# A change to a kernel

A Trainium2 kernel in raw Bass. Each change is traced through the code before it is run; then its result is given, and at the end why.

## The inputs

From the reference program:

~~~python
D_MODEL = 1024
BATCH = 1
SEQ = 1024
DEPTH = 2
SSM_WIDTH = D_MODEL // 2
SSM_GROUP = 16
SSM_GROUPS = SSM_WIDTH // SSM_GROUP
SSM_STATE = 64
DT_MIN = 1e-3
DT_MAX = 1e-1
N_HEADS = 8
QK_NOPE = 64
QK_ROPE = 32
QK_DIM = QK_NOPE + QK_ROPE
V_DIM = 64
Q_LORA = 256
KV_LORA = 128
ROPE_BASE = 10000.0
Q_BLOCK = 128
D_FF = -(-8 * D_MODEL // (3 * 256)) * 256
N_MOD = 6
EPS = 1e-6
IN_SIZES = (SSM_WIDTH, Q_LORA, KV_LORA, QK_ROPE, D_MODEL, D_MODEL)
IN_COLS = SSM_WIDTH + Q_LORA + KV_LORA + QK_ROPE + 2 * D_MODEL
kernel_name = "hybrid_s5_mla_adaln_trunk"
~~~

The reference program's inputs, by name, type and shape:

~~~text
x: float32 [1, 1024, 1024]
c: float32 [1, 1024]
positions: int32 [1, 1024]
w_ada: float32 [2, 1024, 6144]
b_ada: float32 [2, 6144]
norm1_g: float32 [2, 1024]
w_in: float32 [2, 1024, 2976]
ssm_a_re: float32 [2, 32, 64]
ssm_a_im: float32 [2, 32, 64]
ssm_log_dt: float32 [2, 32]
ssm_b_re: float32 [2, 32, 64, 16]
ssm_b_im: float32 [2, 32, 64, 16]
ssm_c_re: float32 [2, 32, 16, 64]
ssm_c_im: float32 [2, 32, 16, 64]
ssm_d: float32 [2, 512]
w_glu: float32 [2, 512, 512]
b_glu: float32 [2, 512]
w_a_out: float32 [2, 512, 1024]
q_norm_g: float32 [2, 256]
w_uq: float32 [2, 256, 768]
kv_norm_g: float32 [2, 128]
w_uk: float32 [2, 128, 512]
w_uv: float32 [2, 128, 512]
w_b_out: float32 [2, 512, 1024]
w_out: float32 [2, 1024, 1024]
norm2_g: float32 [2, 1024]
w_gate: float32 [2, 1024, 2816]
w_up: float32 [2, 1024, 2816]
w_down: float32 [2, 2816, 1024]
final_g: float32 [1024]
~~~

## The kernel

This version passes the check below. Parts that the changes do not touch are left out, as marked.

~~~python
from contextlib import ExitStack
import math
import numpy as np
import concourse.bass as bass
from concourse import mybir
from concourse.alu_op_type import AluOpType as ALU
ACT = mybir.ActivationFunctionType
F32 = mybir.dt.float32
F32R = mybir.dt.float32r
BF16 = mybir.dt.bfloat16
I32 = mybir.dt.int32
P = 128
# ... lines 13 to 21 left out
SSM_GROUP, SSM_STATE = 16, 64
DVE_CONSTS = 6
S_MAG, S_MAG8, S_AD, S_AD8, S_DT, S_K, S_T1, S_T2, S_NR, S_DEN, S_CR, S_CI, S_SCI = range(6, 19)
# ... lines 25 to 27 left out
    def __init__(self, sem, per_layer, before=0):
        self.sem, self.per_layer, self.before = sem, per_layer, before
    def at(self, l, n):
        return l * self.per_layer + (n + self.before)
# ... lines 32 to 50 left out
    for first, v in ((ROW_B_ADA, b_ada), (ROW_N1, norm1_g), (ROW_N2, norm2_g), (ROW_BGLU, b_glu), (ROW_QN, q_norm_g),
                     (ROW_KVN, kv_norm_g), (ROW_C, c), (ROW_FG, final_g[None])):
# ... lines 53 to 67 left out
def trunk(nc, x, c, positions, pos_q, row_consts, state_space, rope_const, w_first, w_ada, w_in, w_glu, w_a_out, w_uq, w_uk, w_uv,
# ... lines 69 to 71 left out
    KT = D // P
    TT = SEQ // P
    HALF = SEQ // 2
    SSM = w_glu.shape[1]
    G, N_STATE, M = SSM // SSM_GROUP, SSM_STATE, SSM_GROUP
    CH = 8
    NC = SEQ // CH
    Q_LORA, KV_LORA = w_uq.shape[1], w_uk.shape[1]
    HEADS = w_uk.shape[2] // QK_NOPE
    PAIRS = HEADS // 2
# ... lines 82 to 85 left out
    assert CH * M == P and FT % 2 == 0 and CHUNKS % 2 == 1
    U_U = 0
    U_GATE = 4
    U_CKV, U_CQ, U_KR = 20, 21, 23
# ... lines 90 to 95 stand in the diff
    U_OUT = 42
    U_FFN = 50
    UNITS = U_FFN + 3 * FT
# ... lines 99 to 101 left out
    u_dram = nc.dram_tensor("u_scratch", (P, G, CH, M), F32, kind="Internal").ap()
    y_dram = nc.dram_tensor("y_scratch", (4, P, SEQ), F32, kind="Internal").ap()
# ... lines 104 to 108 left out
    with ctx:
# ... lines 110 to 118 left out
        ident = sb("ident", [P, P])
# ... lines 120 to 136 left out
        tk = sb("tk", [P, SEQ])
# ... lines 138 to 143 left out
        d_t, ldt = (s5p[:, 4 * G * M + n * G:4 * G * M + (n + 1) * G] for n in (2, 3))
# ... lines 145 to 153 left out
        k_hi = sb("k_hi", [P, 2, SEQ], F32R)
        place(128)
        latn_lo = sb("latn_lo", [P, 3, SEQ], F32R)
        k_lo = sb("k_lo", [P, 2, SEQ], F32R)
# ... lines 158 to 162 left out
        uc = sb("uc", [P, G, CH, M])
        place(96)
        lat = sb("lat", [P, 3, SEQ])
        lat_sq = sb("lat_sq", [P, 3, SEQ])
        lat_rb = sb("lat_rb", [P, 2, SEQ])
        place(108)
        kr_t = sb("kr_t", [P, 2, SEQ])
# ... lines 170 to 190 left out
        o_hi = sb("o_hi", [P, PAIRS, SEQ], F32R)
        o_lo = sb("o_lo", [P, PAIRS, SEQ], F32R)
# ... lines 193 to 195 left out
        c_n = sb("c_n", [P, G, M])
        pw_s = sb("pw_s", [P, 2, G, CH + 1])
        sm = sb("sm", [P, 20, G])
# ... lines 199 to 203 left out
        ub = sb("ub", [P, 2, 4, P])
# ... lines 205 to 223 left out
        yt_q = sb("yt_q", [P, SEQ])
# ... lines 225 to 234 left out
        yg_hi = sb("yg_hi", [P, 4, SEQ], F32R)
        place(128)
        yg_lo = sb("yg_lo", [P, 4, SEQ], F32R)
# ... lines 238 to 262 left out
        half = sb("half", [P, SEQ])
# ... lines 264 to 271 left out
        ps = ctx.enter_context(nc.psum_tensor("ps", [P, 8, 512], F32))
        def pair(b, lo=0, hi=P):
            return ps[lo:hi, b:b + 2, :].rearrange("p a b -> p (a b)")
        credits = []
        def count(name, per_layer, before=0, credit=0):
            counter = Count(ctx.enter_context(nc.semaphore(name)), per_layer, before + credit)
            if credit:
                credits.append((counter, credit))
            return counter
# ... lines 281 to 283 left out
        w_lo_done = count("w_lo_done", UNITS, credit=1)
        unit_used = count("unit_used", UNITS, credit=1)
# ... lines 286 to 314 left out
        z_act = count("z_act", 8 + 2 * KT)
        tables_ready = count("tables_ready", 0)
        tables_stored = count("tables_stored", 48)
# ... lines 318 to 324 stand in the diff
        mod_ready = count("mod_ready", 6, 2)
# ... lines 326 to 334 left out
        lat_hi_done = count("lat_hi_done", 3)
# ... lines 336 to 342 stand in the diff
        k_hi_done = count("k_hi_done", 4 * PAIRS)
        q_hi_done = count("q_hi_done", 4 * PAIRS)
        q_ready = count("q_ready", 4 * PAIRS)
# ... lines 346 to 360 left out
        o_ready = count("o_ready", 2 * PAIRS)
        s5_loaded = count("s5_loaded", 16)
        s5_pe = count("s5_pe", 8, -1, credit=2)
# ... lines 364 to 370 stand in the diff
        toe_col_done = count("toe_col_done", 8)
        toe_mm = count("toe_mm", 8, credit=2)
        toe_ready = count("toe_ready", 8, credit=1)
        v12_mm = count("v12_mm", 8)
        rot_step = count("rot_step", 18 * 8, credit=1)
        y_gelu = count("y_gelu", 8, credit=1)
        yt_mm = count("yt_mm", 8)
        yt_ev = count("yt_ev", 8)
# ... lines 379 to 381 left out
        glu_sig = count("glu_sig", 4)
        glu_mul = count("glu_mul", 4, credit=1)
        yg_hi_done = count("yg_hi_done", 4)
        yg_ready = count("yg_ready", 4)
        gl_loaded = count("gl_loaded", 32 * KT)
        mg_free = count("mg_free", KT, credit=2)
# ... lines 388 to 400 left out
        def wait(eng, counter, l, n):
            if counter.at(l, n) > 0:
                eng.wait_ge(counter.sem, counter.at(l, n))
        def apart(eng):
            eng.sem_inc(waited.sem, 1)
# ... lines 406 to 408 left out
        def unit_ready(eng, l, n, q=0):
            eng.wait_ge(w_lo_done.sem, w_lo_done.at(l, n + 1) + 2 * q)
# ... lines 411 to 419 left out
        PLAIN = [(lambda t: t, lambda t: t)]
# ... lines 421 to 430 left out
        def split_hi(act, l, n, q=0, pieces=PLAIN):
            s = n % 2
            act.wait_ge(raw_loaded[s].sem, raw_loaded[s].at(l, 32 * (n // 2 + 1)) + 32 * q)
            if l or n:
                act.wait_ge(unit_used.sem, unit_used.at(l, n - 1) + 2 * q)
            for dst, src in pieces:
                last = act.activation(dst(whi[:, s, :]), src(raw[:, s, :]), ACT.Copy)
            last.then_inc(w_hi_done.sem, 1)
        def split_lo(pool, l, n, q=0, pieces=PLAIN):
            s = n % 2
            pool.wait_ge(w_hi_done.sem, w_hi_done.at(l, n + 1) + 2 * q)
            for dst, src in pieces:
                last = pool.tensor_tensor(dst(wlo[:, s, :]), src(raw[:, s, :]), dst(whi[:, s, :].bitcast(F32)),
                                          ALU.subtract)
            last.then_inc(w_lo_done.sem, 1)
        def load_unit(sp, l, n, parts, q=0):
            s = n % 2
            if l or n:
                sp.wait_ge(w_lo_done.sem, w_lo_done.at(l, n - 1) + 2 * q)
# ... lines 450 to 452 left out
        def products(pe, outs, w_h, w_l, xs, first, last):
            for o, (x_h, _) in zip(outs, xs):
                pe.matmul(o, w_h, x_h, start=first, stop=False)
            for o, (_, x_l) in zip(outs, xs):
                pe.matmul(o, w_h, x_l, start=False, stop=False)
# ... lines 458 to 472 stand in the diff
            if step < 0 or step >= STEPS:
# ... lines 474 to 489 left out
        def tile_products(pe, s, bank, hi, lo, kts, n_cols=P, col=0, first=True, last=True):
            kts = list(kts)
            view_h = whi[:, s, :].rearrange("p (k n) -> p k n", n=n_cols)
            view_l = wlo[:, s, :].rearrange("p (k n) -> p k n", n=n_cols)
            for wk, xk in kts:
                end = products(pe, [ps[:, bank, :], ps[:, bank + 1, :]], view_h[:, wk, col:col + P],
                               view_l[:, wk, col:col + P], halves(hi, lo, xk),
                               first and wk == kts[0][0], last and wk == kts[-1][0])
            return end
# ... lines 499 to 503 left out
        def _(sp):
# ... lines 505 to 528 left out
            for l in range(DEPTH):
# ... lines 530 to 545 left out
                for side, table in enumerate((tq, tk)):
                    sp.dma_start(rope_dram[side], table[:, :]).then_inc(tables_stored.sem, 16)
                sp.wait_ge(c_stored.sem, 16)
                wait(sp, sq_mm, l, 2)
# ... lines 550 to 561 stand in the diff
                        m, k = n // KT + 2, n % KT
                        load_ada(l, m, k, ada_used.at(l, n - 1))
# ... lines 564 to 571 left out
                for t in range(2 * KT + 4):
                    if t < 2 * KT:
                        gate_unit(U_GATE + t, t)
                    else:
# ... lines 576 to 582 stand in the diff
                sp.dma_start(mask[:, :, :], mask_dram).then_inc(tables_loaded.sem, 16)
                wait(sp, yt_stored, l, 64)
                apart(sp)
                for side, table in enumerate((tq, tk)):
# ... lines 587 to 594 left out
                def glu_units():
                    for a in range(2):
# ... lines 597 to 608 stand in the diff
                        wait(sp, o_norm, l, n - 1)
                        apart(sp)
# ... lines 611 to 616 stand in the diff
                    if i:
                        row_scales(i - 1, 1)
# ... lines 619 to 622 left out
                    else:
                        wait(sp, side_mm, l, 10 * PAIRS)
                        apart(sp)
                        wait(sp, q_ready, l, 4 * PAIRS)
                        apart(sp)
# ... lines 628 to 634 stand in the diff
                    load_unit(sp, l, U_MERGE + t, [(dst[:, 0:4, :], w_a_out[l][:, col].rearrange("(k p) n -> p k n", p=P)),
                                                   (dst[:, 4:8, :], w_b_out[l][:, col].rearrange("(k p) n -> p k n", p=P))])
                def out_unit(t):
                    load_unit(sp, l, U_OUT + t, tile_unit(t, w_out[l], slice(t * P, (t + 1) * P)))
# ... lines 639 to 645 left out
                    return [(raw[:, n % 2, k * 4 * P:(k + 1) * 4 * P], src[k]) for k in range(2)]
# ... lines 647 to 652 stand in the diff
                    wait(sp, side, l, 16 * KT)
                    apart(sp)
                for t in range(KT):
                    wait(sp, mg_free, l, t)
# ... lines 657 to 663 left out
                for t in range(KT):
# ... lines 665 to 668 left out
                    if t == 0:
                        wait(sp, unit_used, l, U_OUT)
# ... lines 671 to 675 left out
                def chunk_units(cc, q, tile, after_first=None):
                    n = U_FFN + 4 + 6 * cc
                    for a in range(2):
                        for w_i, w in enumerate((w_gate, w_up)):
                            first = tile + 2 + 2 * cc + a
# ... lines 681 to 684 left out
                    for d in range(2):
                        first = tile + 2 * cc
# ... lines 687 to 708 left out
        def _(pool):
            pool.memset(ident[:, :], 0.0).then_inc(pool_const.sem, 1)
# ... lines 711 to 725 left out
            for t in range(2):
                split_lo(pool, 0, U_U + t)
# ... lines 728 to 734 stand in the diff
                        return v[:, grp, :].unsqueeze(2).broadcast_to([P, 4, CH, M])
# ... lines 736 to 750 left out
                    def outputs():
                        (re, im), (nre, sim) = ((t[:, 0], t[:, 1]) for t in (abar_powers, pw_s))
                        step[0] += 6 if step[0] == 9 * b else 0
# ... lines 754 to 760 stand in the diff
                for b in range(8):
                    inputs, outputs = matrices(b)
# ... lines 763 to 769 stand in the diff
                split_lo(pool, l, U_KR, 0, KR)
                split_lo(pool, l, U_HEAD, 0, HEAD)
                split_lo(pool, l, U_HEAD + 1, 0, HEAD)
                wait(pool, w_lo_done, l, U_HEAD + 2)
# ... lines 774 to 780 stand in the diff
                    wait(pool, q_hi_done, l, n + 1)
                    pool.tensor_tensor(q_lo[:, head, half_cols(t)], q_f[:, half_cols(t)],
                                       q_hi[:, head, half_cols(t)].bitcast(F32), ALU.subtract).then_inc(q_ready.sem, 1)
# ... lines 784 to 788 left out
                def head_lo(i, head):
                    rows, n = slice(64 * head, 64 * head + 64), 2 * i + head
                    wait(pool, o_hi_done, l, n + 1)
                    pool.tensor_tensor(o_lo[rows, i, :], o_un[rows, :], o_hi[rows, i, :].bitcast(F32), ALU.subtract)\
# ... lines 793 to 808 stand in the diff
                        if i + 1 < PAIRS:
                            split_lo(pool, l, U_HEAD + 2 * (i + 1) + u, 0, HEAD)
                        else:
                            split_lo(pool, l, U_GLU + u)
# ... lines 813 to 818 left out
                    if i + 1 < PAIRS:
                        for t in range(2):
                            query_lo(QE, i + 1, t)
                        wait(pool, q_ready, l, 4 * i + 6)
# ... lines 823 to 826 left out
                    if i:
# ... lines 828 to 841 stand in the diff
                    split_lo(pool, l, U_OUT + n + 2)
# ... lines 843 to 866 left out
        def _(pe):
# ... lines 868 to 875 left out
            def mean_squares(l, o):
                occ, half = divmod(o, 2)
# ... lines 878 to 892 left out
            for l in range(DEPTH):
# ... lines 894 to 916 left out
                for k in range(U_FIRST):
                    wait(pe, h_ready, l, h_number(1, k) + 1)
                    last = u_products(k, range(4, CH))
                    if k % 2:
                        last.then_inc(unit_used.sem, 1)
                for k in range(U_FIRST, KT):
                    wait(pe, h_ready, l, h_number(1, k) + 1)
                    last = u_products(k, U_STEPS)
                    if k % 2:
                        last.then_inc(unit_used.sem, 1)
                def batch_transposes(b):
# ... lines 928 to 931 left out
                    if b >= 3 and b % 2:
                        wait(pe, yt_ev, l, b - 1)
                    for side in range(2):
                        for g in range(4):
                            src = (be, m_v2)[side][:, j, g, :, :]
# ... lines 937 to 943 stand in the diff
                    last.then_inc(s5_tr.sem, 1)
                def batch_states(b):
# ... lines 946 to 951 left out
# ... lines 952 to 958 stand in the diff
                    for jj in range(CH):
                        lo = (CH - 1 - jj) * M
                        last = pe.matmul(ps[:, 6, jj * 4 * M:(jj + 1) * 4 * M], shift[:, lo:lo + P],
                                         toe_col[:, :, :].rearrange("p g m -> p (g m)"), start=True, stop=True)
                    last.then_inc(toe_mm.sem, 1)
                def batch_outputs(b):
                    j = b % 2
                    wait(pe, mat_step, l, 9 * b + 9)
                    wait(pe, toe_ready, l, b + 1)
                    wait(pe, rot_step, l, 18 * b + 18)
                    wait(pe, y_gelu, l, b)
# ... lines 970 to 990 left out
                def half_unit(u, b, half):
                    end = tile_products(pe, u % 2, b, h_hi, h_lo, [(k, k) for k in range(4 * half, 4 * half + 4)],
                                        first=(half == 0), last=(half == 1))
                    if half:
                        end[1].then_inc(unit_used.sem, 1)
                for t in range(2 * KT):
                    unit_ready(pe, l, U_GATE + t)
                    wait(pe, z_act, l, 2 * t + 2 if t < 2 else 7 + t)
                    for half in range(2):
                        half_unit(U_GATE + t, 2 * (t % 2), half)
                        if t == 1 and half == 0:
                            wait(pe, z_act, l, 8)
                        s5_part(2 * t + half)
# ... lines 1004 to 1010 stand in the diff
# ... lines 1011 to 1025 left out
                wait(pe, z_act, l, 7 + 2 * KT)
                latent_unit(U_CKV)
                wait(pe, z_act, l, 8 + 2 * KT)
# ... lines 1029 to 1041 stand in the diff
                    unit_ready(pe, l, u)
                    w_h, w_l = whi[:, u % 2, :], wlo[:, u % 2, :]
                    for k in range(2):
                        end = products(pe, [ps[:, bank, :]], w_h[:, k * P:(k + 1) * P], w_l[:, k * P:(k + 1) * P],
                                       [halves(latn_hi, latn_lo, k)[t]], k == 0, k == 1)
                    end[0].then_inc(side_mm.sem, 1)
# ... lines 1048 to 1051 left out
                def values(i, t, bank):
                    s = (U_HEAD + 2 * i + 1) % 2
                    unit_ready(pe, l, U_HEAD + 2 * i + 1)
                    for a in range(4):
                        tok = slice((4 * t + a) * P, (4 * t + a + 1) * P)
                        o = ps[:, bank, a * P:(a + 1) * P]
                        pe.matmul(o, latn_hi[:, 2, tok], whi[:, s, 256:384], start=True, stop=False)
                        pe.matmul(o, latn_hi[:, 2, tok], wlo[:, s, 256:384], start=False, stop=False)
                        last = pe.matmul(o, latn_lo[:, 2, tok], whi[:, s, 256:384], start=False, stop=True)
                    last.then_inc(side_mm.sem, 1)
                def scores(step):
                    i, g = divmod(step, 2 * TT)
                    head = g // TT
                    q = slice((g % TT) * P, (g % TT + 1) * P)
                    b = 2 * (step % 2)
                    if g % TT == 0:
# ... lines 1068 to 1074 stand in the diff
                        kk = half_cols(t)
                        first = pe.matmul(ps[:, b + t, :], q_hi[:, head, q], k_hi[:, head, kk], start=True, stop=False)
                        if g == 6:
                            first.then_inc(unit_used.sem, 1)
                        pe.matmul(ps[:, b + t, :], q_hi[:, head, q], k_lo[:, head, kk], start=False, stop=False)
                        last = pe.matmul(ps[:, b + t, :], q_lo[:, head, q], k_hi[:, head, kk], start=False, stop=True)
                    last.then_inc(s_mm.sem, 1)
# ... lines 1082 to 1088 stand in the diff
                        for k in range(4):
# ... lines 1090 to 1093 left out
                def outputs(n, part):
                    i, m = divmod(n // 2, 4)
                    head = m // 2
                    if n % TT == 0:
                        wait(pe, side_out, l, 10 * i + 7 + part)
# ... lines 1099 to 1112 left out
                for t in range(2):
# ... lines 1114 to 1123 stand in the diff
                    if step < STEPS:
# ... lines 1125 to 1128 left out
                    if side:
                        kind, i, t = side
                        wait(pe, side_out, l, side_number(*side))
# ... lines 1132 to 1140 left out
                for a in range(2):
                    unit_ready(pe, l, U_GLU + a)
                    for kts in (Y_ORDER[:2], Y_ORDER[2:]) if a == 0 else (Y_ORDER,):
                        if a == 0:
                            wait(pe, y_ready, l, 2 if kts[0] == 0 else 4)
                        for nn in range(2):
                            if 2 * a + nn == 3:
                                wait(pe, o_sum, l, 4 * PAIRS)
                            for k in kts:
# ... lines 1150 to 1166 stand in the diff
                    for k in range(KT):
                        if n == 0:
                            wait(pe, mg_ready, l, KT if k == KT - 1 else KT - 1)
                        end = tile_products(pe, n % 2, 2 * (n % 2), mg_hi, mg_lo, [(k, k)],
                                            first=(k == 0), last=(k == KT - 1))
                    end[1].then_inc(unit_used.sem, 1)
# ... lines 1173 to 1180 left out
                last_out(KT - 2, 1, range(KT)).then_inc(unit_used.sem, 1)
# ... lines 1182 to 1184 left out
                last_out(KT - 1, 1, range(4, KT)).then_inc(unit_used.sem, 1)
                def up_products(n, q, c_static, c_reg, tiles=(0, 1)):
                    for a in tiles:
                        for w_i in range(2):
# ... lines 1189 to 1197 left out
                            end = tile_products(pe, u % 2, b, h_hi, h_lo, [(k, k) for k in range(KT)])
# ... lines 1199 to 1270 left out
        def _(act):
            def copy(dst, src):
                return act.activation(dst, src, ACT.Copy)
# ... lines 1274 to 1313 left out
            for l in range(DEPTH):
# ... lines 1315 to 1319 left out
                for o, k in H_ORDER[5:]:
                    hidden_hi(l, o, k)
                    if (o, k) == (0, 5):
# ... lines 1323 to 1333 stand in the diff
                    if n < CH - 1:
                        wait(act, u_mm, l, n + 1)
                    else:
# ... lines 1337 to 1348 stand in the diff
                def batch_column(b):
                    wait(act, toe_col_mm, l, b + 1)
                    copy(toe_col[:, :, :], ps[:, 6, 0:4 * M].rearrange("p (g m) -> p g m", g=4))\
# ... lines 1352 to 1357 stand in the diff
                                   ps[:, 7, :].rearrange("p (g j m) -> p j g m", g=4, m=M),
                                   ACT.Gelu_apprx_tanh).then_inc(y_gelu.sem, 1)
                def channel_rows(q):
                    for s in range(2):
                        wait(act, yt_mm, l, 2 * q + s + 1)
                        if q and s == 0:
# ... lines 1364 to 1370 stand in the diff
                        if part == 0:
# ... lines 1372 to 1378 left out
                for t in range(2 * KT):
# ... lines 1380 to 1382 left out
                    wait(act, unit_used, l, U_GATE + t + 1)
                    if t >= 2:
                        wait(act, gst_spilled[t % 2], l, 16 * (t // 2))
                    act.activation(gst[:, t % 2, :], pair(2 * (t % 2)), ACT.Sigmoid).then_inc(z_act.sem, 1)
                    wait(act, z_act, l, 9 + t)
                    act.dma_start(gate_dram[t], gst[:, t % 2, :]).then_inc(gst_spilled[t % 2].sem, 16)
                    s5_part(2 * t + 1)
# ... lines 1390 to 1397 stand in the diff
                    act.activation(std[:, side, :], ps[:, 2 * side, 0:TT], ACT.Sqrt, bias=eps_col[:, :])\
                        .then_inc(lat_std.sem, 1)
                def latent_scale(side):
                    wait(act, lat_rb_mm, l, side + 1)
                    copy(lat_rb[:, side, :], pair(2 * side)).then_inc(lat_rb_ready.sem, 1)
                def latent_hi(n):
                    wait(act, lat_t, l, n + 1)
                    copy(latn_hi[:, LATENT_ORDER[n], :], lat[:, LATENT_ORDER[n], :]).then_inc(lat_hi_done.sem, 1)
# ... lines 1406 to 1432 left out
                def value_hi(i, t, bank):
                    wait(act, side_mm, l, side_number(VS, i, t) + 1)
                    copy(v_st[:, 4 * t:4 * t + 4, 0::3, :], ps[:, bank, :].rearrange("p (k a n) -> p k a n", k=4, a=2))\
                        .then_inc(v_hi_done.sem, 1)
                def head_part(M):
# ... lines 1438 to 1440 left out
                    if i and m % 2 == 0:
                        wait(act, o_ready, l, 2 * (i - 1) + head + 1)
                    wait(act, pv_mm, l, 2 * (M + 1))
                    copy(o_un[rows, half_cols(m % 2)], ps[rest, 6, :]).then_inc(o_part.sem, 1)
                def head_hi(i, head):
                    rows = slice(64 * head, 64 * head + 64)
                    wait(act, o_norm, l, 2 * i + head + 1)
                    copy(o_hi[rows, i, :], o_un[rows, :]).then_inc(o_hi_done.sem, 1)
# ... lines 1449 to 1451 left out
                    key_hi(KE, 0, t, 2 + t)
# ... lines 1453 to 1459 stand in the diff
                    if step >= 8 and step % 4 == 0:
# ... lines 1461 to 1467 left out
                    if 2 <= step < STEPS + 2:
                        T = step - 2
# ... lines 1470 to 1593 left out
        def _(dve):
            def lo_of(out, value, hi):
                return dve.tensor_tensor(out, value, hi.bitcast(F32), ALU.subtract)
# ... lines 1597 to 1695 left out
            for l in range(DEPTH):
# ... lines 1697 to 1777 left out
                s5(dve.memset(pq[:, :, :, 0:1], 0.0), False)
# ... lines 1779 to 1787 stand in the diff
                        return powers[:, side, 2, grp, 0:8].unsqueeze(3).broadcast_to([P, 4, 8, 16])
# ... lines 1789 to 1802 left out
                def states(b):
# ... lines 1804 to 1807 left out
                                              .rearrange("p (g c) -> p g c", g=4), ALU.mult), side == 1)
# ... lines 1809 to 1815 stand in the diff
                    for side in range(2):
                        rot(dve.tensor_tensor(pq[:, side, :, 1:], rot_b[:, side, :, 0:NC - 1], g_sb[:, :, 0:NC - 1],
# ... lines 1818 to 1827 stand in the diff
                def rot(inst, linked=True):
# ... lines 1829 to 1860 left out
                def latent_lo(n):
                    a = LATENT_ORDER[n]
                    wait(dve, lat_hi_done, l, n + 1)
                    lo_of(latn_lo[:, a, :], lat[:, a, :], latn_hi[:, a, :]).then_inc(lat_ready.sem, 1)
# ... lines 1865 to 1870 left out
                latent_lo(1)
# ... lines 1872 to 1879 stand in the diff
                def query_rotated(kind, i, t, bank):
                    n = query_number(kind, i, t)
                    wait(dve, side_mm, l, side_number(kind, i, t) + 1)
                    if n >= 2:
                        wait(dve, q_ready, l, n - 1)
                    dve.tensor_tensor(q_f[:, half_cols(t)], ps[:, bank, :], tq[:, half_cols(t)], ALU.mult)\
                        .then_inc(side_out.sem, 1)
                def key_lo(kind, i, t, bank):
                    head = 1 if kind == KO else 0
                    wait(dve, k_hi_done, l, key_number(kind, i, t) + 1)
                    lo_of(k_lo[0:64, head, half_cols(t)], ps[64 * head:64 * head + 64, bank, :],
                          k_hi[0:64, head, half_cols(t)]).then_inc(side_out.sem, 1)
                def value_lo(i, t, bank):
                    wait(dve, v_hi_done, l, 2 * i + t + 1)
                    lo_of(v_st[:, 4 * t:4 * t + 4, 1:3, :], ps[:, bank, :].rearrange("p (k a n) -> p k a n", k=4, a=2),
                          v_st[:, 4 * t:4 * t + 4, 0::3, :]).then_inc(side_out.sem, 1)
                def head_sum(M):
                    i, m = divmod(M, 4)
                    rows, cols_ = slice(64 * (m // 2), 64 * (m // 2) + 64), half_cols(m % 2)
                    wait(dve, o_part, l, M + 1)
# ... lines 1900 to 1906 left out
                for t in range(2):
                    query_rotated(QE, 0, t, t)
# ... lines 1909 to 1917 stand in the diff
                        head_sum((step - 8) // 4)
# ... lines 1919 to 1926 left out
                    if 2 <= step < STEPS + 2:
                        T = step - 2
                        for t in range(2):
                            wait(dve, pt_hi_done, l, 2 * T + t + 1)
                            at = (slice(None), T // 2 % 2, slice(4 * t, 4 * t + 4), slice((T % 2) * P, (T % 2 + 1) * P))
# ... lines 1932 to 2103 left out
~~~

## The check

Each version is built for the chip and then run in the instruction-level simulator with its race detector on. The run must end, and the outputs must be finite and agree with the reference within bounds. A version can fail by a data race, a semaphore race, a deadlock, NaN or inf, wrong values, a read of memory that it has not written, or a refusal by the build. The simulator fills memory that was never written with NaN and refuses most reads of bytes that still belong to an earlier tile.

## Change 1, to the kernel above

~~~diff
--- before.py
+++ after.py
@@ -90,6 +90,7 @@
     LATENTS = ((2,), (0, 1))
     LATENT_ORDER = (2, 0, 1)
     Y_ORDER = (0, 2, 1, 3)
+    LATENT_BANK = (0, 2, 6, 4)
     U_HEAD = 24
     U_GLU = 32
     U_MERGE = 34
@@ -318,7 +319,8 @@
         tables_loaded = count("tables_loaded", 48)
         yt_stored = count("yt_stored", 64)
         yt_loaded = count("yt_loaded", 64)
-        u_spilled = count("u_spilled", 16)
+        u_low_spilled = count("u_low_spilled", 16)
+        u_rest_spilled = count("u_rest_spilled", 32)
         gst_spilled = [count("gst0_spilled", 16 * KT, credit=1), count("gst1_spilled", 16 * KT, credit=1)]
         ada_loaded = [count("ada0_loaded", 16 * 24), count("ada1_loaded", 16 * 24)]
         ada_used = count("ada_used", 48, credit=2)
@@ -336,7 +338,7 @@
         lat_ready = count("lat_ready", 3)
         kr_done = count("kr_done", 3)
         kr_hi_done = count("kr_hi_done", 2)
-        kr_ready = count("kr_ready", 2)
+        kr_ready = [count("kr0_ready", 1), count("kr1_ready", 1)]
         side_mm = count("side_mm", 10 * PAIRS)
         side_out = count("side_out", 10 * PAIRS)
         v_hi_done = count("v_hi_done", 2 * PAIRS)
@@ -364,7 +366,7 @@
         s5_dve = count("s5_dve", S5_DVE_STEPS)
         s5_act = count("s5_act", 3)
         mat_step = count("mat_step", 9 * 8, credit=1)
-        ub_loaded = [count("ub0_loaded", 16 * 4), count("ub1_loaded", 16 * 4)]
+        ub_loaded = [count("ub0_loaded", 16 * 3), count("ub1_loaded", 16 * 3)]
         s5_tr = count("s5_tr", 3 * 8)
         s5_tr_ev = count("s5_tr_ev", 3 * 8, credit=1)
         toe_col_mm = count("toe_col_mm", 8)
@@ -458,15 +460,17 @@
             return [pe.matmul(o, w_l, x_h, start=False, stop=last) for o, (x_h, _) in zip(outs, xs)]
         def halves(hi, lo, k):
             return [(hi[:, k, t * HALF:(t + 1) * HALF], lo[:, k, t * HALF:(t + 1) * HALF]) for t in range(2)]
+        S5_ORDER = (4, 5, 0, 1, 2, 3, 6, 7)
+        def first_group(b):
+            return 4 * S5_ORDER[b]
         STEPS = 2 * TT * PAIRS
         U_STEPS = (1, 2, 3, 4, 0, 5, 6, 7)
         U_BANK = (7, 0, 1, 2, 3, 4, 5, 6)
         U_FIRST = 4
-        H_ORDER = ([(0, k) for k in range(5)] + [(1, k) for k in range(4)] + [(0, k) for k in range(5, KT)]
-                   + [(1, k) for k in range(4, KT)])
+        H_ORDER = [(0, k) for k in range(5)] + [(1, k) for k in range(5)] + [(t, k) for k in range(5, KT) for t in range(2)]
         def h_number(o, k):
             return H_ORDER.index((o, k)) if o < 2 else KT * o + k
-        Y_STEPS = (STEPS - 4, STEPS - 2, STEPS, STEPS + 1)
+        Y_STEPS = (STEPS - 4, STEPS - 2, STEPS + 2, STEPS + 3)
         QE, KE, QO, VS, KO = range(5)
         def side_of(step):
             i, g = divmod(step, 2 * TT)
@@ -550,12 +554,14 @@
                 apart(sp)
                 sp.dma_start(c_bc[:, :], c_dram.broadcast_to([P, D])).then_inc(c_loaded.sem, 16)
                 def ub_load(b):
-                    wait(sp, u_spilled, l, 16)
+                    wait(sp, u_low_spilled, l, 16)
                     apart(sp)
-                    if b >= 2:
-                        wait(sp, s5_tr, l, 3 * (b - 1))
-                        apart(sp)
-                    sp.dma_start(ub[:, b % 2, :, :], u_dram[:, 4 * b:4 * b + 4].rearrange("c g j m -> c g (j m)"))\
+                    wait(sp, u_rest_spilled, l, 32)
+                    apart(sp)
+                    wait(sp, s5_tr, l, 3 * (b - 1))
+                    apart(sp)
+                    at = first_group(b)
+                    sp.dma_start(ub[:, b % 2, :, :], u_dram[:, at:at + 4].rearrange("c g j m -> c g (j m)"))\
                         .then_inc(ub_loaded[b % 2].sem, 16)
                 def ada_pair(t):
                     for n in (2 * t, 2 * t + 1):
@@ -576,7 +582,7 @@
                         latent_unit(t - 2 * KT)
                     if 3 <= t < 2 * KT + 3:
                         ada_pair(t - 3)
-                    if t >= 3 and t % 2 and (t - 3) // 2 < 8:
+                    if t >= 3 and t % 2 and 2 <= (t - 3) // 2 < 8:
                         ub_load((t - 3) // 2)
                 wait(sp, s5_pe, l, 9)
                 apart(sp)
@@ -597,12 +603,14 @@
                         src = w_glu[l][:, 2 * a * P:(2 * a + 2) * P].rearrange("(k p) n -> p k n", p=P)
                         dst = raw[:, a, :].rearrange("p (k n) -> p k n", k=4)
                         load_unit(sp, l, U_GLU + a, [(dst[:, 0:2, :], src[:, 0:2, :]), (dst[:, 2:4, :], src[:, 2:4, :])])
-                def row_scales(i, head):
+                def scales_out(i, head):
                     n = 2 * i + head
                     wait(sp, p_inv, l, n + 1)
                     apart(sp)
                     sp.dma_start(inv_dram[n].rearrange("(t p) -> p t", p=P), row_inv[:, head, :],
                                  allow_slow_non_contiguous=True).then_inc(inv_stored.sem, 16)
+                def scales_back(i, head):
+                    n = 2 * i + head
                     wait(sp, inv_stored, l, 16 * (n + 1))
                     apart(sp)
                     if i:
@@ -611,6 +619,9 @@
                     sp.dma_start(inv_bc[64 * head:64 * head + 64, :],
                                  inv_dram[n].rearrange("(o n) -> o n", o=1).broadcast_to([64, SEQ]))\
                         .then_inc(inv_loaded.sem, 16)
+                def row_scales(i, head):
+                    scales_out(i, head)
+                    scales_back(i, head)
                 head_units(0)
                 head_units(1)
                 for i in range(PAIRS):
@@ -628,7 +639,7 @@
                         for q in range(4):
                             sp.dma_start(yt[:, q, :], y_dram[q]).then_inc(yt_loaded.sem, 16)
                     row_scales(i, 0)
-                row_scales(PAIRS - 1, 1)
+                scales_out(PAIRS - 1, 1)
                 def merge_unit(t):
                     col = slice(t * P, (t + 1) * P)
                     dst = raw[:, t % 2, :].rearrange("p (k n) -> p k n", k=8)
@@ -647,6 +658,7 @@
                 apart(sp)
                 merge_unit(0)
                 merge_unit(1)
+                scales_back(PAIRS - 1, 1)
                 wait(sp, glu_mul, l, 4)
                 apart(sp)
                 for side in gst_spilled:
@@ -728,7 +740,7 @@
             for l in range(DEPTH):
                 def matrices(b):
                     j, step = b % 2, [9 * b]
-                    grp = slice(4 * b, 4 * b + 4)
+                    grp = slice(first_group(b), first_group(b) + 4)
                     def by_powers(v, powers):
                         return v[:, grp, powers].unsqueeze(3).broadcast_to([P, 4, CH, M])
                     def by_channels(v):
@@ -754,7 +766,7 @@
                         wait(pool, s5_pe, l, b)
                         combine(m_1[:, j], nre, c_st, im, c_sw, slice(1, CH + 1), ALU.subtract)
                     return inputs, outputs
-                for n in range(U_U + 2, U_GATE + 1):
+                for n in range(U_U + 2, U_GATE + 2):
                     split_lo(pool, l, n)
                 wait(pool, s5_dve, l, S5_DVE_STEPS)
                 wait(pool, tables_stored, l, 48)
@@ -763,7 +775,8 @@
                     if b:
                         split_lo(pool, l, U_GATE + 2 * b)
                     inputs()
-                    split_lo(pool, l, U_GATE + 2 * b + 1)
+                    if b:
+                        split_lo(pool, l, U_GATE + 2 * b + 1)
                     outputs()
                 for n in (U_CKV, U_CQ, U_CQ + 1):
                     split_lo(pool, l, n)
@@ -774,7 +787,7 @@
                 def rotary_lo(head):
                     wait(pool, kr_hi_done, l, head + 1)
                     pool.tensor_tensor(k_lo[64:P, head, :], kr_t[64:P, 0, :], k_hi[64:P, head, :].bitcast(F32),
-                                       ALU.subtract).then_inc(kr_ready.sem, 1)
+                                       ALU.subtract).then_inc(kr_ready[head].sem, 1)
                 def query_lo(kind, i, t):
                     n = query_number(kind, i, t)
                     head = 1 if kind == QO else 0
@@ -793,16 +806,13 @@
                         .then_inc(o_ready.sem, 1)
                 for t in range(2):
                     query_lo(QE, 0, t)
-                wait(pool, q_ready, l, 2)
-                rotary_lo(0)
-                wait(pool, kr_ready, l, 1)
                 for i in range(PAIRS):
                     for t in range(2):
                         query_lo(QO, i, t)
                     if i == 0:
                         wait(pool, q_ready, l, 4)
                         rotary_lo(1)
-                        wait(pool, kr_ready, l, 2)
+                        wait(pool, kr_ready[1], l, 1)
                     if i:
                         head_lo(i - 1, 0)
                     for u in range(2):
@@ -828,14 +838,17 @@
                         wait(pool, o_ready, l, 2 * i)
                         apart(pool)
                 head_lo(PAIRS - 1, 0)
+                wait(pool, o_ready, l, 2 * PAIRS - 1)
+                apart(pool)
+                split_lo(pool, l, U_MERGE)
+                wait(pool, w_lo_done, l, U_MERGE + 1)
+                apart(pool)
                 head_norm(PAIRS - 1, 1)
                 head_lo(PAIRS - 1, 1)
                 wait(pool, o_ready, l, 2 * PAIRS)
                 apart(pool)
-                apart(pool)
-                with pool.Fori(0, 4) as i:
-                    for j in range(2):
-                        split_lo(pool, l, U_MERGE + j, i)
+                for n in range(1, KT):
+                    split_lo(pool, l, U_MERGE + n)
                 split_lo(pool, l, U_OUT)
                 split_lo(pool, l, U_OUT + 1)
                 for n in range(KT - 2):
@@ -937,7 +950,10 @@
                             last = pe.transpose(ps[:, 4 + side, g * P:(g + 1) * P],
                                                 src.rearrange("p j m -> p (j m)"), ident[:, 0:P])
                         last.then_inc(s5_tr.sem, 1)
-                    wait(pe, ub_loaded[j], l, 16 * (b // 2 + 1))
+                    if b >= 2:
+                        wait(pe, ub_loaded[j], l, 16 * (b // 2))
+                    else:
+                        wait(pe, z_act, l, 8)
                     wait(pe, toe_ready, l, b)
                     for g in range(4):
                         last = pe.transpose(ps[:, 6, g * P:(g + 1) * P], ub[:, j, g, :], ident[:, 0:P])
@@ -952,7 +968,7 @@
                     last.then_inc(v12_mm.sem, 1)
                     for g in range(4):
                         last = pe.matmul(ps[:, 6, g * M:(g + 1) * M], be[:, j, g, :, :].rearrange("p j m -> p (j m)"),
-                                         c_n[:, 4 * b + g, :], start=True, stop=True)
+                                         c_n[:, first_group(b) + g, :], start=True, stop=True)
                     last.then_inc(toe_col_mm.sem, 1)
                 def batch_shifts(b):
                     wait(pe, toe_col_done, l, b + 1)
@@ -1004,7 +1020,7 @@
                 def latent_unit(u):
                     unit_ready(pe, l, u)
                     for half in range(2):
-                        half_unit(u, 2 * (u - U_CKV), half)
+                        half_unit(u, LATENT_BANK[u - U_CKV], half)
                         if u < U_CQ + 1:
                             s5_part(32 + 2 * (u - U_CKV) + half)
                 def latent_squares(side):
@@ -1029,13 +1045,13 @@
                 latent_unit(U_CQ)
                 channel_rows(3)
                 latent_squares(0)
-                wait(pe, yt_ev, l, 8)
+                wait(pe, toe_ready, l, 8)
+                wait(pe, y_gelu, l, 8)
                 latent_unit(U_CQ + 1)
                 latent_scale(0)
                 latent_squares(1)
                 latent_scale(1)
-                wait(pe, toe_ready, l, 8)
-                wait(pe, y_gelu, l, 8)
+                wait(pe, yt_ev, l, 8)
                 latent_unit(U_KR)
                 def queries(kind, i, t, bank):
                     u = U_HEAD + 2 * i + (kind == QO)
@@ -1068,7 +1084,7 @@
                         wait(pe, q_ready, l, 4 * i + 2 * head + 2)
                         wait(pe, side_out, l, 10 * i + (10 if head else 4))
                     if step in (0, TT):
-                        wait(pe, kr_ready, l, 1 + head)
+                        wait(pe, kr_ready[head], l, 1)
                     if step >= 2:
                         wait(pe, p_exp, l, step - 1)
                     for t in range(2):
@@ -1082,7 +1098,7 @@
                 def transposes(T):
                     wait(pe, p_exp, l, T + 1)
                     if T == 0:
-                        wait(pe, side_out, l, 6)
+                        wait(pe, side_out, l, 7)
                     for t in range(2):
                         if T:
                             wait(pe, pt_ready[t], l, T)
@@ -1114,10 +1130,10 @@
                     queries(QE, 0, t, t)
                 for t in range(2):
                     keys(0, t, 2 + t)
-                queries(QO, 0, 0, 4)
-                queries(QO, 0, 1, 5)
+                queries(QO, 0, 0, 6)
+                queries(QO, 0, 1, 7)
                 wait(pe, kr_done, l, 2)
-                values(0, 0, 6)
+                values(0, 0, 4)
                 for step in range(STEPS + 4):
                     if 2 <= step < STEPS + 2:
                         transposes(step - 2)
@@ -1150,17 +1166,20 @@
                                 end = glu_products(a, nn, k)
                             if kts[-1] == Y_ORDER[-1]:
                                 end[1].then_inc((glu_mm, unit_used)[nn].sem, 1)
-                wait(pe, o_ready, l, 2 * PAIRS)
-                apart(pe)
-                with pe.Fori(0, 4) as i:
-                    for j in range(2):
-                        unit_ready(pe, l, U_MERGE + j, i)
-                        pe.wait_ge(mg_free.sem, mg_free.at(l, j - 1) + 2 * i)
-                        tile_products(pe, j, 4 * j + 2, o_hi, o_lo, [(4 + k, k) for k in range(4)])
-                        if j == 0:
-                            wait(pe, yg_ready, l, 4)
-                        end = tile_products(pe, j, 4 * j, yg_hi, yg_lo, [(k, k) for k in range(4)])
-                        end[1].then_inc(unit_used.sem, 1)
+                for t in range(KT):
+                    j = t % 2
+                    unit_ready(pe, l, U_MERGE + t)
+                    wait(pe, mg_free, l, t - 1)
+                    if t == 0:
+                        wait(pe, glu_sig, l, 2)
+                    for k in range(PAIRS):
+                        if t == 0:
+                            wait(pe, o_ready, l, 2 * (k + 1))
+                        tile_products(pe, j, 4 * j + 2, o_hi, o_lo, [(4 + k, k)], first=(k == 0), last=(k == PAIRS - 1))
+                    if t == 0:
+                        wait(pe, yg_ready, l, 4)
+                    end = tile_products(pe, j, 4 * j, yg_hi, yg_lo, [(k, k) for k in range(4)])
+                    end[1].then_inc(unit_used.sem, 1)
                 for n in range(KT - 2):
                     unit_ready(pe, l, U_OUT + n)
                     wait(pe, wo_ev, l, n - 1)
@@ -1323,11 +1342,11 @@
                         split_hi(act, l, U_U + 2)
                 wait(act, s5_loaded, l, 16)
                 act.activation(sm[:, S_DT, :], ldt, ACT.Exp).then_inc(s5_act.sem, 1)
+                split_hi(act, l, U_U + 3)
                 wait(act, s5_dve, l, S5_EXP_READY)
                 act.activation(sm[:, S_MAG:S_MAG + 2, :], sm[:, S_AD:S_AD + 2, :], ACT.Exp).then_inc(s5_act.sem, 1)
                 wait(act, s5_dve, l, S5_ANGLES_READY)
                 act.activation(trig[:, :, :], sm[:, 0:6, :], ACT.Sin).then_inc(s5_act.sem, 1)
-                split_hi(act, l, U_U + 3)
                 split_hi(act, l, U_GATE)
                 wait(act, x_spilled, l, 16)
                 for n, j in enumerate(U_STEPS):
@@ -1337,12 +1356,14 @@
                         wait(act, unit_used, l, U_GATE)
                     copy(uc[:, :, j, :], ps[:, U_BANK[j], :].rearrange("p (g m) -> p g m", m=M)).then_inc(z_act.sem, 1)
                 wait(act, z_act, l, 8)
-                act.dma_start(u_dram, uc[:, :, :, :]).then_inc(u_spilled.sem, 16)
+                act.dma_start(u_dram[:, 0:8], uc[:, 0:8, :, :]).then_inc(u_low_spilled.sem, 16)
+                act.dma_start(u_dram[:, 24:32], uc[:, 24:32, :, :]).then_inc(u_rest_spilled.sem, 16)
+                act.dma_start(u_dram[:, 8:16], uc[:, 8:16, :, :]).then_inc(u_rest_spilled.sem, 16)
                 split_hi(act, l, U_GATE + 1)
                 def batch_transposed(b):
-                    if b == 0:
-                        wait(act, u_spilled, l, 16)
                     for s, (dst, bank) in enumerate(((mt_1, 4), (mt_2, 5), (ut, 6))):
+                        if b == 0 and s == 2:
+                            wait(act, u_low_spilled, l, 16)
                         wait(act, s5_tr, l, 3 * b + s + 1)
                         copy(dst[:, b % 2, :, :], ps[:, bank, :].rearrange("p (g n) -> p g n", g=4))\
                             .then_inc(s5_tr_ev.sem, 1)
@@ -1352,6 +1373,8 @@
                         .then_inc(toe_col_done.sem, 1)
                 def batch_outputs(b):
                     wait(act, s5_pe, l, b + 2)
+                    if b == 0:
+                        wait(act, u_rest_spilled, l, 32)
                     if b >= 2 and b % 2 == 0:
                         wait(act, yt_mm, l, b)
                     act.activation(yc[:, :, (b % 2) * 4 * M:(b % 2 + 1) * 4 * M].rearrange("p j (g m) -> p j g m", m=M),
@@ -1364,7 +1387,7 @@
                             wait(act, yt_stored, l, 16 * q)
                         copy(yt_q[:, half_cols(s)], ps[:, 4 + s, :]).then_inc(yt_ev.sem, 1)
                     wait(act, yt_ev, l, 2 * q + 2)
-                    act.dma_start(y_dram[q], yt_q[:, :]).then_inc(yt_stored.sem, 16)
+                    act.dma_start(y_dram[S5_ORDER[2 * q] // 2], yt_q[:, :]).then_inc(yt_stored.sem, 16)
                 def s5_part(h):
                     b, part = divmod(h - 2, 4)
                     if 0 <= b < 8:
@@ -1390,8 +1413,8 @@
                 def latent(n):
                     a = LATENT_ORDER[n]
                     wait(act, unit_used, l, U_CKV + n + 1)
-                    copy(lat[:, a, :], pair(2 * n))
-                    act.activation(lat_sq[:, a, :], pair(2 * n), ACT.Square,
+                    copy(lat[:, a, :], pair(LATENT_BANK[n]))
+                    act.activation(lat_sq[:, a, :], pair(LATENT_BANK[n]), ACT.Square,
                                    scale=math.sqrt(D / (Q_LORA, Q_LORA, KV_LORA)[a])).then_inc(lat_sq_ready.sem, 1)
                 def latent_rms(side):
                     wait(act, lat_ss, l, side + 1)
@@ -1453,7 +1476,7 @@
                 rotary_key(0)
                 for t in range(2):
                     query_hi(QO, 0, t)
-                value_hi(0, 0, 6)
+                value_hi(0, 0, 4)
                 rotary_key(1)
                 for step in range(STEPS + 5):
                     i, g = divmod(step, 2 * TT)
@@ -1779,9 +1802,8 @@
                 s5(dve.memset(shift[:, P:], 0.0), False)
                 s5(dve.tensor_copy(shift[:, 0:P], ident[:, :]))
                 assert n_s5[0] == S5_DVE_STEPS, n_s5[0]
-                wait(dve, u_spilled, l, 16)
                 def rotations(b):
-                    grp = slice(4 * b, 4 * b + 4)
+                    grp = slice(first_group(b), first_group(b) + 4)
                     def fine(side):
                         return powers[:, side, 1, grp, :].unsqueeze(2).broadcast_to([P, 4, 8, 16])
                     def coarse(side):
@@ -1809,7 +1831,7 @@
                     rot(dve.tensor_tensor(t2, t0, t1, ALU.add))
                     for g in range(4):
                         rot(dve.tensor_tensor_scan(out=g_sb[:, g, :],
-                                                   data0=sm[:, S_MAG8, 4 * b + g:4 * b + g + 1].broadcast_to([P, NC]),
+                                                   data0=sm[:, S_MAG8, first_group(b) + g:first_group(b) + g + 1].broadcast_to([P, NC]),
                                                    data1=z_tmp[:, 2, g, :], initial=0.0, op0=ALU.mult, op1=ALU.add),
                             g == 3)
                     wait(dve, s5_pe, l, b + 1)
@@ -1818,10 +1840,12 @@
                                               ALU.mult), False)
                     assert n_rot[0] == 18 * (b + 1)
                     wait(dve, toe_mm, l, b + 1)
+                    if b == 0:
+                        wait(dve, u_rest_spilled, l, 32)
                     for g in range(4):
                         last = dve.scalar_tensor_tensor(
                             toe[:, j, g, :].rearrange("p (j m) -> p j m", m=M),
-                            ident[:, 0:P].rearrange("p (j m) -> p j m", m=M), d_t[:, 4 * b + g:4 * b + g + 1],
+                            ident[:, 0:P].rearrange("p (j m) -> p j m", m=M), d_t[:, first_group(b) + g:first_group(b) + g + 1],
                             ps[:, 6, :].rearrange("p (j g m) -> p g j m", g=4, m=M)[:, g], ALU.mult, ALU.add)
                     last.then_inc(toe_ready.sem, 1)
                 n_rot = [0]
@@ -1872,8 +1896,8 @@
                 latent_lo(2)
                 wait(dve, unit_used, l, U_KR + 1)
                 wait(dve, tables_loaded, l, 48)
-                dve.tensor_tensor(kr_t[64:P, 0, :], pair(6, 0, 64), tk[0:64, :], ALU.mult).then_inc(kr_done.sem, 1)
-                dve.tensor_tensor(kr_t[64:P, 1, :], pair(6, 64, P), tk[64:P, :], ALU.mult).then_inc(kr_done.sem, 1)
+                dve.tensor_tensor(kr_t[64:P, 0, :], pair(4, 0, 64), tk[0:64, :], ALU.mult).then_inc(kr_done.sem, 1)
+                dve.tensor_tensor(kr_t[64:P, 1, :], pair(4, 64, P), tk[64:P, :], ALU.mult).then_inc(kr_done.sem, 1)
                 def key_rotated():
                     wait(dve, kr_done, l, 2)
                     dve.tensor_tensor(kr_t[64:P, 0, :], kr_t[64:P, 0, :], kr_t[64:P, 1, :], ALU.add).then_inc(kr_done.sem, 1)
@@ -1909,9 +1933,11 @@
                 key_rotated()
                 for t in range(2):
                     key_lo(KE, 0, t, 2 + t)
+                wait(dve, kr_hi_done, l, 1)
+                lo_of(k_lo[64:P, 0, :], kr_t[64:P, 0, :], k_hi[64:P, 0, :]).then_inc(kr_ready[0].sem, 1)
                 for t in range(2):
-                    query_rotated(QO, 0, t, 4 + t)
-                value_lo(0, 0, 6)
+                    query_rotated(QO, 0, t, 6 + t)
+                value_lo(0, 0, 4)
                 for step in range(STEPS + 5):
                     i, g = divmod(step, 2 * TT)
                     if step >= 8 and step % 4 == 0:
~~~

### Trace

1. Hunks in order.
- `LATENT_BANK = (0, 2, 6, 4)` is added.
- `u_spilled` splits into `u_low_spilled` (16) and `u_rest_spilled` (32).
- `kr_ready` becomes two semaphores, and `ub_loaded` drops to 3 loads each.
- `S5_ORDER`/`first_group` are added; `H_ORDER` and `Y_STEPS` are altered.
- SP: `ub_load` runs only for b >= 2; `row_scales` is split, with `scales_back(PAIRS - 1, 1)` after two merge loads.
- Pool: new groups; `U_GATE + 1` is split earlier; `rotary_lo(0)` is gone; `U_MERGE` is split before `head_norm(PAIRS - 1, 1)`; the merge loop is unrolled.
- PE: `ub` wait, `c_n` index, latent banks, waits swapped, QO to banks 6/7, values to bank 4, merge loop unrolled.
- ACT: `U_U + 3` earlier, three spills, new waits, y row index, latent banks.
- DVE: `u_spilled` wait removed, groups, kr in bank 4, `k_lo[64:P, 0]` written here.

2. Who writes `ub` for batches 0 and 1? PE still reads `ub[:, j, g, :]`, and SP loads only b = 2..7. `uc` is [P, 32, 8, 16] fp32, 512 bytes per group and 16384 in all; `ub` is [P, 2, 4, 128], 4096 bytes. Batches 0 and 1 are groups 16..19 and 20..23, exactly 4096 bytes of `uc` at offset 8192 with the same inner layout, and they are the only groups not spilled. So `ub` must overlay those bytes. The `place` lines for `ub` and `uc` are left out, so the address itself is not visible; every number fits that reading. PE waits `z_act` 8, after all eight `uc` copies.

3. Do the `ub` counts fit? j = 0 has b = 2, 4, 6, and PE waits 16, 32, 48; j = 1 has 3, 5, 7, the same. The load for b = 2 waits `s5_tr` 3, which is batch 0's third transpose, the last reader of slot 0. For b = 7 it waits 18, batch 5's last. Loads read groups 0, 4, 8, 12, 24, 28, all within the spilled 0:8, 8:16, 24:32; SP waits 16 and 32, the full DMA totals. Closed.

4. Could S5 writers overwrite unspilled `uc` groups? `ut` waits `u_low_spilled`, DVE's `toe` waits `u_rest_spilled` 32, and ACT's `yc` write waits it too. `mt_1`, `mt_2`, and the rotation buffers now have no spill wait; their placement is left out, and nothing printed shows an overlap.

5. Are all group indices moved together? Pool `grp`, DVE `grp`, `S_MAG8`, `d_t` and `c_n` all use `first_group(b)`. Output rows: q = 0..3 give `S5_ORDER[2q] // 2` = 2, 0, 1, 3; pairs (4,5), (0,1), (2,3), (6,7) are those 128-channel blocks. `yt` is loaded only after `yt_stored` 64. The permutation is consistent.

6. Latent banks. Unit 22 now takes banks 6/7 and unit 23 banks 4/5. PE waits `toe_ready` 8 (bank 6) and `y_gelu` 8 (bank 7) before unit 22, and `yt_ev` 8 (banks 4, 5) before unit 23. Batch 7's outputs are issued at h = 33, in `latent_unit(U_CKV)`, before those waits. ACT reads `pair(LATENT_BANK[n])` = 0, 2, 6 and DVE `pair(4, ...)`. Scales use banks 0..3, so nothing collides.

7. First attention banks. QO writes 6/7, whose last reader, ACT's Square on bank 6, precedes the squares of side 1. Values write bank 4 after `kr_done` 2. `transposes(0)` now waits `side_out` 7; DVE's order is QE 1-2, KE 3-4, QO 5-6, value 7, so bank 4 is drained. The first `outputs` waits at least 7, beyond the 5 or 6 that QO needs. ACT and DVE both read bank 4, but `value_lo` waits `v_hi_done`.

8. `kr_ready`. Head 0 is incremented once by DVE and head 1 once by Pool, on separate semaphores. DVE's `lo_of` starts its output and both inputs at partition 64 and waits `kr_hi_done` 1. ACT's `rotary_key(0)` stands before `query_hi(QO, ...)`, so ACT does not need DVE's later QO work to get there. PE waits `kr_ready[0]` at step 0 and `kr_ready[1]` at step 8.

9. `H_ORDER`. There are 5 + 5 + 6 = 16 entries, each pair once; (0, 0..4) still lead, so `H_ORDER[5:]` still begins at (1, 0). `U_U + 2` needs unit 0 used, which needs (1, 1), now index 6; the printed trigger (0, 5) is index 10. `U_U + 3` needs unit 1 used, i.e. (1, 3), index 8. It does not depend on ACT's later Exp. DVE's own order is left out.

10. Pool's early `split_lo(U_GATE + 1)` waits for ACT's split after the `uc` copies. Those need the U products and unit lows 2 and 3, all earlier on Pool. ACT's Exp and Sin before them need DVE's S5 steps, and nothing printed makes those wait on Pool's matrices. No cycle.

11. Merge on PE. t = 0 writes banks 2/3 after `glu_sig` 2. By the printed GLU waits, tile n appears to own pair 2n, so tiles 0 and 1 are evicted by then; the exact bank line is left out. Banks 0/1 follow `yg_ready` 4, which also covers banks 4..7 for t = 1. `mg_free` t - 1 equals the old `at(l, j - 1) + 2 * i`. `first` at k = 0 and `last` at k = 3 keep one accumulation group; `o_ready` 2, 4, 6, 8 match Pool's head order.

12. Does Pool's early `split_lo(U_MERGE)` close a cycle? It waits `w_hi_done` for unit 34. ACT's split needs the SP load and `U_GLU` used. SP's `merge_unit(1)` wait needs lows only through unit 33, so `scales_back` follows without needing unit 34. The remaining question is whether ACT splits `U_MERGE` before `head_hi(PAIRS - 1, 1)`, which waits `o_norm` 8 from Pool's now later `head_norm`. The reverse order would hang. Those ACT lines are left out, and the diff does not touch them.

13. Counts: Pool splits `U_MERGE` once and then n = 1..7, eight in all. `Y_STEPS` ends at STEPS + 3, within the ACT and DVE range STEPS + 5. `scales_back` for n = 7 waits `inv_stored` 128 and `o_norm` 6, so the old `inv_bc` rows are free.

14. Weighing: every printed count, bank and index agrees. The riskiest access is PE's read of `ub` for b < 2, ordered after the `uc` copies by `wait(pe, z_act, l, 8)` given the overlay of step 2. Next is the hang of step 12, which depends on ACT's unseen order. The forecast is a pass, with a deadlock the main alternative.

Verdict before the run: it passes the check (chance of passing: 71 in 100).

### Result

The version passed the check. It also gave the right result on a Trainium2 chip.

## Why change 1 passed

A near version failed with a data race:

~~~text
PsumBankConflict: PSUM bank conflict (core 0): PE WRITE(ps) and the earlier Activation READ(ps) both use PSUM bank 2, partitions 0-31, and nothing orders them: the earlier instruction is Activation instruction #488 and engine PE is only synchronized with Activation instructions through #487.
Prior Instruction I-20114 : ACT Activation wait:S[unit_used]>=34 out=[dt.float32@glu_s_126_set+1024:[[2048, 128], [1, 1024]]] in=[dt.float32@ps_set+1024:[[4096, 128], [1, 1024]], dt.float32@pcol_53_set+65:[[87, 128], [1, 1]], 1, 0] func=ActivationFunctionType.Sigmoid  update:S[glu_sig]++1
[cut]
~~~

From that version to this one:

~~~diff
--- before.py
+++ after.py
@@ -1171,4 +1171,6 @@
                     unit_ready(pe, l, U_MERGE + t)
                     wait(pe, mg_free, l, t - 1)
+                    if t == 0:
+                        wait(pe, glu_sig, l, 2)
                     for k in range(PAIRS):
                         if t == 0:
~~~

The tightest place is the unrolled merge on PE. Its first products, `tile_products(pe, j, 4 * j + 2, ...)` at t = 0, write banks 2 and 3. ACT's GLU sigmoid reads those banks: in the message the source is `ps_set+1024` with 1024 fp32 per partition, and the output is `glu_s` +1024. That is the second tile, and it increments `glu_sig`.

The old loop waited `o_ready` at `2 * PAIRS`, which is 8, before any merge product. That wait likely ordered the sigmoid through ACT's `head_hi` and Pool's `head_lo`; the ACT lines that would show it are left out. The new loop starts on `o_ready` 2, so that order is gone for k = 0.

The near version differs only by lacking `wait(pe, glu_sig, l, 2)`. Its message reports a PE write to bank 2 against Activation #488, with PE synchronized only through #487. The added wait covers the second sigmoid's increment.

The rule that two engines may not use one bank and quadrant unordered comes from the PSUM page and the message. Banks 0 and 1 remain behind `wait(pe, yg_ready, l, 4)`, and PE passes that before t = 1 writes banks 4 to 7.

The run on the chip gave the right result.

The trace in hindsight. The forecast was right. Step 11 reached the deciding line, `glu_sig` 2 before banks 2/3, though step 14 ranked the `ub` read as riskiest. 

Step 11's "appears to own pair 2n" was a guess from partly printed lines; the near version's message confirms it for the second tile, at bank 2. Step 12's doubt about ACT's order is settled, since the run ended. Step 2's overlay of `ub` on groups 16 to 23 rested on unseen `place` lines; the pass fits it, but the address stays unprinted. Step 4's missing spill waits also rested on unseen placement, and no race was reported. Step 9 left DVE's order of `H_ORDER` open; the pass shows no fault there.

To carry over. When one wait for a whole set is split into waits per piece so that PE can start earlier, list the readers of the PSUM banks of the first early write, and check that a remaining or new wait covers each one.
